# A change to a kernel

A Trainium2 kernel in Tile. Each change is traced through the code before it is run; then its result is given, and at the end why.

## The inputs

From the reference program:

~~~python
D_MODEL = 1024
BATCH = 1
SEQ = 1024
DEPTH = 1
DEC_BATCH = 8
DEC_SEQ = 8
PAST_LEN = 2048
PAGE_SIZE = 128
SSM_WIDTH = D_MODEL // 2
SSM_GROUP = 16
SSM_GROUPS = SSM_WIDTH // SSM_GROUP
SSM_STATE = 64
DT_MIN = 0.001
DT_MAX = 0.1
N_HEADS = 8
Q_LORA = 384
KV_LORA = 256
QK_NOPE = 64
QK_ROPE = 32
QK_HEAD = QK_NOPE + QK_ROPE
V_HEAD = 64
ROPE_THETA = 10000.0
ATTN_SCALE = QK_HEAD ** -0.5
Q_BLOCK = 128
D_FF = ((8 * D_MODEL // 3 + 255) // 256) * 256
PLE_DIM = 256
EPS = 1e-6
SPLIT_POINTS = (SSM_WIDTH,
                SSM_WIDTH + Q_LORA,
                SSM_WIDTH + Q_LORA + KV_LORA,
                SSM_WIDTH + Q_LORA + KV_LORA + QK_ROPE,
                SSM_WIDTH + Q_LORA + KV_LORA + QK_ROPE + D_MODEL)
D_IN = SPLIT_POINTS[-1] + D_MODEL
kernel_name = 'hybrid_s5_mla_decoder_step'
_first_inputs = setup_inputs
_narrow_inputs = setup_inputs
~~~

The reference program's inputs, by name, type and shape:

~~~text
x_prompt: float32 [1, 1024, 1024]
x_sample: float32 [8, 8, 1024]
p_prompt: float32 [1, 1, 1024, 256]
p_sample: float32 [1, 8, 8, 256]
cache_ckv: float32 [1, 160, 128, 256]
cache_kpe: float32 [1, 160, 128, 32]
state_ssm_re: float32 [1, 8, 32, 64]
state_ssm_im: float32 [1, 8, 32, 64]
page_table: int32 [8, 16]
norm_attn_g: float32 [1, 1024]
w_in: float32 [1, 1024, 3232]
q_norm_g: float32 [1, 384]
w_uq: float32 [1, 384, 8, 96]
kv_norm_g: float32 [1, 256]
w_uk: float32 [1, 256, 8, 64]
w_uv: float32 [1, 256, 8, 64]
q_norm_nope_g: float32 [1, 64]
q_norm_rope_g: float32 [1, 16]
k_norm_nope_g: float32 [1, 64]
k_norm_rope_g: float32 [1, 16]
ssm_lam_re: float32 [1, 32, 64]
ssm_lam_im: float32 [1, 32, 64]
ssm_log_dt: float32 [1, 32]
ssm_b_re: float32 [1, 32, 64, 16]
ssm_b_im: float32 [1, 32, 64, 16]
ssm_c_re: float32 [1, 32, 16, 64]
ssm_c_im: float32 [1, 32, 16, 64]
ssm_d: float32 [1, 512]
w_glu: float32 [1, 512, 512]
w_branch_a: float32 [1, 512, 1024]
w_branch_b: float32 [1, 512, 1024]
w_out: float32 [1, 1024, 1024]
norm_ffn_g: float32 [1, 1024]
w_gate: float32 [1, 1024, 2816]
w_up: float32 [1, 1024, 2816]
w_down: float32 [1, 2816, 1024]
norm_ple_g: float32 [1, 1024]
w_ple_gate: float32 [1, 1024, 1024]
w_ple: float32 [1, 256, 1024]
~~~

## The kernel

This version passes the check below. Parts that the changes do not touch are left out, as marked.

~~~python
import math
from collections import deque
from contextlib import ExitStack
import numpy as np
import concourse.bass as bass
import concourse.tile as tile
from concourse import mybir
from concourse._compat import with_exitstack
F32 = mybir.dt.float32
F32R = mybir.dt.float32r
I32 = mybir.dt.int32
AF = mybir.ActivationFunctionType
# ... lines 13 to 15 left out
DRAM = bass.MemoryType.DRAM
# ... lines 17 to 20 left out
NT = SEQ + NS
CH = ((0, 368), (368, 728), (728, 1088))
# ... lines 23 to 30 left out
FT = 22
FBLK = (4, 4, 4, 4, 3, 3)
# ... lines 33 to 38 left out
WRB = 2
# ... lines 40 to 58 left out
QKORD = (7, 6, 5, 4, 2, 3, 1, 0)
PTN = 4
NYP = (1, 2, 2)
ORD = 'stp'
PPG = 4
PPY = 24
LY = (1, 2)
LV = 2
PSL = 2
# ... lines 68 to 73 stand in the diff
        self.total = 0
        self.tags = {}
        self.live = {}
        self.n = 0
        self.grow(pool, n)
    def get(self, shape, dt=F32, name="t"):
        if not self.q:
            raise RuntimeError("arena full: " + " ".join(sorted(self.live.values())))
        tag = self.q.popleft()
        self.n += 1
        nm = f"{name}_{self.n}"
        t = tag[0].tile(list(shape), dt, name=nm, tag=tag[1])
        self.tags[id(t)] = (tag, t)
        self.live[id(t)] = name
        return t
    def free(self, *ts):
        for t in ts:
            if isinstance(t, (list, tuple)):
                self.free(*t)
                continue
            tag, _ = self.tags.pop(id(t))
            del self.live[id(t)]
            self.q.append(tag)
# ... lines 97 to 103 left out
def body(ctx, tc, I, O):
    nc = tc.nc
    V, A, G, PE, SP = nc.vector, nc.scalar, nc.gpsimd, nc.tensor, nc.sync
    ctx.enter_context(tc.manual_schedule())
    cp = ctx.enter_context(tc.tile_pool(name="const", bufs=1))
    wp = ctx.enter_context(tc.tile_pool(name="wp", bufs=2))
    dr = ctx.enter_context(tc.tile_pool(name="dram", bufs=1, space=DRAM))
    cnt = [0]
    def T(pool, shape, dt=F32, name="c", tag=None, **k):
        cnt[0] += 1
        nm = f"{name}{cnt[0]}"
        return pool.tile(list(shape), dt, name=nm, tag=tag or nm, **k)
    cst = T(cp, list(I["cst"].shape), name="cst")
# ... lines 117 to 133 left out
    gt = T(cp, list(I["gains"].shape), name="gains")
    SP.dma_start(gt, I["gains"])
    g_attn, g_ffn, g_ple = gt[:, 0:8], gt[:, 8:16], gt[:, 16:24]
    g_qn, g_kvn = gt[:, 24:27], gt[:, 27:29]
    g_qrope, g_krope, g_qnope, g_knope = (gt[:, 31 + i:32 + i] for i in range(4))
    g_k96 = gt[0:96, 29:30]
    ssm_d = gt[:, 35:39]
    Rt = T(cp, [128, NTT], name="Rt")
    fin = T(cp, [128, 32, 9], name="fin")
# ... lines 143 to 158 stand in the diff
            h = T(wp, [128, 8, 128], F32R, "wh", tag="wh")
            l = T(wp, [128, 8, 128], F32R, "wl", tag="wl")
            A.activation(h, r, AF.Copy)
            V.tensor_tensor(l, r, f(h), op=ALU.subtract)
            his[u], los[u] = h, l
            nxt["split"] = u + 1
            w_load()
    def w_block():
        b = nxt["blk"]
# ... lines 168 to 174 stand in the diff
        nxt["blk"] = -(-nxt["blk"] // 8) * 8
        w = w_block()
        u = nxt["blk"] // 8
        nxt["blk"] += 7
        return his[u].rearrange("p b c -> p (b c)"), los[u].rearrange("p b c -> p (b c)")
    side = []
    def spawn(gen, wait=0):
        side.append([gen, wait])
    def tick(n=1):
        for s in list(side):
            s[1] -= n
            if s[1] <= 0:
                try:
                    s[1] = next(s[0]) or 1
                except StopIteration:
                    side.remove(s)
    def drain():
        while side:
            tick(1000)
    sb = ctx.enter_context(tc.tile_pool(name="sb", bufs=1))
    S = Arena(sb, N_SLOTS)
    def split(hi, lo, x, g=None, leng=None):
        if g is None:
            A.activation(hi, x, AF.Copy)
            (leng or V).tensor_tensor(lo, x, f(hi), op=ALU.subtract)
        else:
            A.activation(hi, x, AF.Copy, scale=g)
            V.scalar_tensor_tensor(lo, x, g, f(hi), op0=ALU.mult, op1=ALU.subtract)
    def mm3(ps, xh, xl, first, last, w=None, chunks=CH, tk=True):
        wh, wl = w or w_block()
        for j, (a, b) in enumerate(((wh, xh), (wh, xl), (wl, xh))):
            for c, (c0, c1) in enumerate(chunks):
                PE.matmul(ps[c][:, :c1 - c0], a, b[:, c0:c1], start=first and j == 0, stop=last and j == 2)
        if tk:
            tick()
    def rsqrt(out, x, n, t1, t2):
        V.tensor_scalar(t1, x, 1.0 / n, EPS, op0=ALU.mult, op1=ALU.add)
        V.tensor_scalar(out.bitcast(I32), t1.bitcast(I32), -0.5, 1597463007.0, op0=ALU.mult, op1=ALU.add)
        for _ in range(3):
# ... lines 214 to 216 left out
    def rsqrt_pool(out, x, n, t1, t2):
        G.tensor_scalar(t1, x, 1.0 / n, EPS, op0=ALU.mult, op1=ALU.add)
        V.tensor_scalar(out.bitcast(I32), t1.bitcast(I32), -0.5, 1597463007.0, op0=ALU.mult, op1=ALU.add)
        for _ in range(3):
# ... lines 221 to 224 left out
    def small(shape, dt=F32):
        return T(cp, shape, dt, "sm", tag="sm%d" % int(np.prod(shape[1:])), bufs=2 if np.prod(shape[1:]) > 200 else 4)
    def token_sums(x, k, ind, n, y=1):
        h = S.get([k, NT], F32R, "sh")
        l = S.get([k, NT], F32R, "sl")
        A.activation(h, x, AF.Copy)
        V.tensor_tensor(l, x, f(h), op=ALU.subtract)
# ... lines 232 to 234 left out
        for t in range(NTT):
            for j, z in enumerate((h, l)):
                PE.matmul(p[:, t * n:t * n + n], z[:, TOK[t]:TOK[t] + 128], ind, start=j == 0, stop=j == 1)
        S.free(h, l)
        return p[:, :NTT * n].rearrange("p (t n) -> p t n", n=n)
    def run(gen):
        try:
            while True:
                next(gen)
        except StopIteration as e:
            return e.value
    def row_bcast(psget, cols, out):
        for t0, t1 in ((0, 4), (4, 8), (8, 9)):
            p = psget()
            for t in range(t0, t1):
                PE.transpose(p[:, (t - t0) * 128:(t - t0 + 1) * 128], cols[:, t:t + 1].to_broadcast([128, 128]), ident)
            if t0 < 8:
                A.activation(out[:, t0 * 128:t1 * 128], p, AF.Copy)
            else:
                A.activation(out[:, 1024:1088], p[:, 64:128], AF.Copy)
    def stats(acc, n, out, rb, y=(1, 1, 2)):
        V.tensor_tensor(acc[0], acc[0], acc[1], op=ALU.add)
        S.free(acc[1])
        yield y[0]
        p = yield from token_sums(acc[0], 128, onesr[:, 0:2], 2, y[1])
# ... lines 260 to 262 left out
    def sum_squares(k, x, acc):
        if k < 2:
            A.activation(acc[k], x, AF.Square)
        else:
            s = S.get([128, NT], name="sq")
            A.activation(s, x, AF.Square)
            (V if k % 2 == 0 else G).tensor_tensor(acc[k % 2], acc[k % 2], s, op=ALU.add)
            S.free(s)
    gaS = T(dr, [8, 128, NT], name="gaS")
    gbS = T(dr, [8, 128, NT], name="gbS")
    maS = T(dr, [8, 128, NT], name="maS")
    uS = T(dr, [4, 128, NT], name="uS")
    yS = T(dr, [4, 8, 16, 8, NCHK], name="yS")
    zS = T(dr, [4, 128, NT], name="zS")
    boS = T(dr, [4, 128, NT], name="boS")
    pM = ctx.enter_context(tc.tile_pool(name="psM", bufs=1, space=PSUM))
    psA = tc.tile_pool(name="psA", bufs=1, space=PSUM)
    pA = psA.__enter__()
    mi = [0]
    def d3():
        return [T(pA, [128, 512], F32, "d", tag="d", bufs=6) for _ in range(3)]
# ... lines 284 to 291 left out
    A.activation(warm, warm, AF.Copy)
    xh, xl = [], []
    acc = [S.get([128, NT], name="acc") for _ in range(2)]
    xs = []
    for k in range(8):
        x = S.get([128, NT], name="x")
        SP.dma_start(x, I["xT"][k])
# ... lines 299 to 301 left out
    SP.dma_start(cst, I["cst"])
    spA = S.get([128, 96 + 512], name="spA")
    SP.dma_start(spA, I["spA"])
    Bab = S.get([128, 2, 32, 16], name="Bab")
    SP.dma_start(Bab, I["Bab"])
    ps2 = [d3(), d3()]
    uraw = []
    def u_raw(m):
        t = S.get([128, NT], name="ur")
        for c, (c0, c1) in enumerate(CH):
            A.activation(t[:, c0:c1], ps2[m][c][:, :c1 - c0], AF.Copy)
        uraw.append(t)
    for k in range(8 + ULAG):
        if k < 8:
            h = S.get([128, NT], F32R, "xh")
            l = S.get([128, NT], F32R, "xl")
            if k == 1:
                w_split()
            split(h, l, xs[k], g_attn[:, k:k + 1])
            if k == 0:
                w_split()
            sum_squares(k, xs[k], acc)
            xh.append(h)
            xl.append(l)
            S.free(xs[k])
        for m, kk in ((0, k), (1, k - ULAG)):
            if 0 <= kk < 8:
                mm3(ps2[m], xh[kk], xl[kk], kk == 0, kk == 7, w=(his[m][:, kk], los[m][:, kk]), tk=False)
        if k == 7:
            for r, x in ((onesr, ones), (ind8r, ind8), (roper, ropeind)):
                A.activation(r, x, AF.Copy)
            Rb = S.get([128, NT], name="Rb")
            st_gen = stats(acc, 1024, Rt, Rb, AY)
            next(st_gen)
            u_raw(0)
            w_split()
            next(st_gen)
    u_raw(1)
    nxt["blk"] = 16
    spawn(st_gen, AY[0])
    def mtile(evac):
        ps = d3()
        for k in range(8):
            mm3(ps, xh[k], xl[k], k == 0, k == 7)
        evac(ps)
    def ev_gate(m, dst):
        def ev(ps):
            t = S.get([128, NT], name="gt")
            for c, (c0, c1) in enumerate(CH):
                V.tensor_tensor(t[:, c0:c1], ps[c][:, :c1 - c0], Rb[:, c0:c1], op=ALU.mult)
            o = S.get([128, NT], name="go")
            A.activation(o, t, AF.Sigmoid)
            G.dma_start(dst[m], o)
            S.free(t, o)
        return ev
    def u_store(m, src):
        t = S.get([128, 8, NCHK], name="u")
        for c, (c0, c1) in enumerate(CH):
            V.tensor_tensor(t[:, :, c0 // 8:c1 // 8].rearrange("p s j -> p j s"),
                            src[c].rearrange("p (j s) -> p j s", s=8),
                            Rb[:, c0:c1].rearrange("p (j s) -> p j s", s=8), op=ALU.mult)
        G.dma_start(uS[m].rearrange("p (s j) -> p s j", s=8), t)
        S.free(t)
    def ev_u(m):
        def ev(ps):
            if m == 2:
                for i in range(2):
                    u_store(i, [uraw[i][:, c0:c1] for c0, c1 in CH])
                    S.free(uraw[i])
            u_store(m, [ps[c][:, :c1 - c0] for c, (c0, c1) in enumerate(CH)])
        return ev
    Cab = S.get([128, 2, 32, 16], name="Cab")
    SP.dma_start(Cab, I["Cab"])
    SM = {}
    def ssm_tables():
        lamr, lami, ldt = spA[:, 0:32], spA[:, 32:64], spA[:, 64:96]
        tn = [0]
        tp = [S.get([128, 32, 32], name="tiny") for _ in range(2)]
# ... lines 380 to 388 left out
        def frac(p):
            k = tiny()
            V.tensor_scalar(k, p, MAGIC, MAGIC, op0=ALU.add, op1=ALU.subtract)
            return tt(p, k, ALU.subtract)
        def fine_exp(out, x, sh):
            b = [S.get(sh, name="fe") for _ in range(4)]
# ... lines 395 to 398 left out
            V.tensor_scalar(k, k, MAGIC, None, op0=ALU.subtract)
# ... lines 400 to 417 left out
        thl = tt(th, thh, ALU.subtract)
# ... lines 419 to 422 left out
        def ts(a, c):
# ... lines 424 to 426 left out
        s1 = frac(ts(thh, I1))
        s2 = frac(ts(thl, I1))
        s3 = frac(ts(thh, I2))
        rest = tt(ts(thl, I2), ts(thh, I3), ALU.add)
        tot = tt(tt(tt(s1, s2, ALU.add), s3, ALU.add), rest, ALU.add)
        t1h = tiny()
        V.tensor_scalar(t1h, tot, 3072.0, 3072.0, op0=ALU.add, op1=ALU.subtract)
        t1l = tt(tt(tt(tt(s1, t1h, ALU.subtract), s2, ALU.add), s3, ALU.add), rest, ALU.add)
        b3 = [128, 32, 33]
        jb = jmul[:, None, :].to_broadcast(b3)
        ph = S.get(b3, name="ph")
        kk = S.get(b3, name="kk")
        st = S.get(b3, name="st")
        ct = S.get(b3, name="ct")
        yield 1
        def wrap():
            V.tensor_scalar(kk, ph, MAGIC, MAGIC, op0=ALU.add, op1=ALU.subtract)
            V.tensor_tensor(ph, ph, kk, op=ALU.subtract)
        G.tensor_tensor(ph, jb, t1h[:, :, None].to_broadcast(b3), op=ALU.mult)
# ... lines 446 to 450 left out
        V.tensor_tensor(ph, ph, kk2, op=ALU.add)
# ... lines 452 to 454 left out
        V.tensor_scalar(ph2, ph, 0.25, None, op0=ALU.add)
        V.tensor_scalar(kk2, ph2, MAGIC, MAGIC, op0=ALU.add, op1=ALU.subtract)
        G.tensor_tensor(ph2, ph2, kk2, op=ALU.subtract)
        yield 2
        A.activation(st, ph, AF.Sin, scale=TWO_PI)
        A.activation(ct, ph2, AF.Sin, scale=TWO_PI)
# ... lines 461 to 472 left out
        V.tensor_scalar(Prs, Pr, sgn, None, op0=ALU.mult)
        V.tensor_scalar(Pin, Pi, -1.0, None, op0=ALU.mult)
        V.tensor_scalar(PiS, Pi, nsgn, None, op0=ALU.mult)
# ... lines 476 to 485 left out
        V.tensor_scalar(f2, fi, nsgn, None, op0=ALU.mult)
# ... lines 487 to 489 left out
        BB = S.get([128, 2, 32, 16], name="BB")
# ... lines 491 to 499 left out
        SM.update(st=st, ct=ct, pw=pw, pw2=pw2, BB=BB, Pr=Pr, Pi=Pi, Prs=Prs, Pin=Pin, PiS=PiS, pm=pm)
    def ssm_block(q):
        g0 = 8 * q
        gs = slice(g0, g0 + 8)
        Pr, Prs, Pin, PiS, pm, BB, st, ct = (SM[k] for k in ("Pr", "Prs", "Pin", "PiS", "pm", "BB", "st", "ct"))
# ... lines 505 to 519 left out
        by = [128, 8, 8, 16]
        G.tensor_tensor(Y, BB[:, 0, gs, None, :].to_broadcast(by), Pr[:, gs, 0:8, None].to_broadcast(by), op=ALU.mult)
        V.tensor_tensor(Y2, BB[:, 1, gs, None, :].to_broadcast(by), PiS[:, gs, 0:8, None].to_broadcast(by), op=ALU.mult)
        V.tensor_tensor(Y, Y, Y2, op=ALU.add)
# ... lines 524 to 555 left out
        G.tensor_tensor(Tc, Ac, Bc, op=ALU.mult)
        V.tensor_tensor(t1, As, Bs, op=ALU.mult)
        V.tensor_tensor(Tc, Tc, t1, op=ALU.subtract)
        G.tensor_tensor(Ts, As, Bc, op=ALU.mult)
        V.tensor_tensor(t2, Ac, Bs, op=ALU.mult)
        V.tensor_tensor(Ts, Ts, t2, op=ALU.add)
# ... lines 562 to 583 left out
        V.tensor_tensor(t1, t1, t2, op=ALU.add)
# ... lines 585 to 600 left out
        V.tensor_tensor(e1, e1, e2, op=ALU.add)
# ... lines 602 to 652 left out
        for c, (c0, c1) in enumerate(CH):
# ... lines 654 to 668 left out
        for c, (c0, c1) in enumerate(CH):
# ... lines 670 to 684 left out
        V.tensor_tensor(r2, Rt, Rt, op=ALU.mult)
        V.tensor_tensor(r2, r2, pq[:, :, 0], op=ALU.mult)
        rsqrt(F1, r2, 384, small([128, NTT]), small([128, NTT]))
        V.tensor_tensor(F1, F1, Rt, op=ALU.mult)
        V.tensor_tensor(F2, F1, F1, op=ALU.mult)
# ... lines 690 to 721 left out
    def k_rotary():
# ... lines 723 to 728 left out
        V.tensor_tensor(r, x, cs[0], op=ALU.mult)
        G.tensor_tensor(sw, sw, cs[1], op=ALU.mult)
        yield 2
        V.tensor_tensor(r, r, sw, op=ALU.add)
# ... lines 733 to 736 left out
        hx = S.get([8, 512], name="hexp")
# ... lines 738 to 741 left out
        A.activation(x, r, AF.Copy, scale=g_krope[0:48])
# ... lines 743 to 758 left out
    drain()
# ... lines 760 to 767 left out
        ps = d3()
        for c, (c0, c1) in enumerate(CH):
# ... lines 770 to 772 left out
        for c, (c0, c1) in enumerate(CH):
            A.activation(row[:, c0:c1], ps[c][:8, :c1 - c0], AF.Copy)
        S.free([x[0] for x in sqs])
# ... lines 776 to 784 left out
    def sq_split(x, ind):
        k = x.shape[0]
        hl = [S.get([k, NT], F32R, "sq") for _ in range(2)]
# ... lines 788 to 792 left out
        ps = d3()
# ... lines 794 to 797 left out
        for c, (c0, c1) in enumerate(CH):
# ... lines 799 to 829 left out
        split(h, l, x, leng=G)
# ... lines 831 to 839 left out
        A.activation(Qh, q, AF.Copy, scale=g_qnope)
# ... lines 841 to 843 left out
        V.scalar_tensor_tensor(Ql, q, g_qnope, f(Qh), op0=ALU.mult, op1=ALU.subtract)
# ... lines 845 to 849 left out
        G.tensor_tensor(Kl, kk, f(Kh), op=ALU.subtract)
# ... lines 851 to 856 left out
        for hh_, ts in ((2 * m + 1, odd), (2 * m, even)):
# ... lines 858 to 907 left out
        ps = d3()
# ... lines 909 to 912 left out
        for c, (c0, c1) in enumerate(CH):
# ... lines 914 to 931 left out
    G.tensor_scalar(rq, rq, SCALE, 1.0, op0=ALU.mult, op1=ALU.mult)
# ... lines 933 to 935 left out
    psC = tc.tile_pool(name="psC", bufs=1, space=PSUM, reuse_waits="tile")
# ... lines 937 to 939 left out
    def p_set(j):
        P = [S.get([128, 1024], name="P") for _ in range(4)]
# ... lines 942 to 963 left out
    def qk(h, i):
# ... lines 965 to 968 left out
        for c0 in range(0, n, 512):
# ... lines 970 to 976 left out
        for _ in range(QKLAG):
            yield
        P = Pt[h % 2][i]
# ... lines 980 to 983 left out
    def pv(h, g, kt):
        last = 4 * g + 3
# ... lines 986 to 988 left out
        c0 = max(kt - 4 * g, 0) * 128
# ... lines 990 to 996 left out
        hl = ptb[ptn[0] % PTN]
        ptn[0] += 1
        split(hl[:, 0, c0:], hl[:, 1, c0:], p[:, c0:])
        for _ in range(PVLAG):
# ... lines 1001 to 1039 left out
        for _ in range(len(active)):
# ... lines 1041 to 1061 left out
    def d_prep():
# ... lines 1063 to 1077 left out
        for k in range(2):
# ... lines 1079 to 1083 left out
            A.activation(qtil[:, k].rearrange("p b h q -> p h b q"), p.rearrange("p (h b q) -> p h b q", h=8, b=8), AF.Copy)
        S.free(wT)
        wuA = S.get([128, 2, 2, 256], F32R, name="wuA")
        split(wuA[:, :, 0], wuA[:, :, 1], wuk[:, :, 0:256])
        yield 1
        WB = [S.get([128, 2, 384], F32R, "WB") for _ in range(2)]
        for k in range(2):
            split(WB[k][:, 0, 64:320], WB[k][:, 1, 64:320], wuk[:, k, 256:512])
# ... lines 1092 to 1098 left out
        G.tensor_tensor(qrs[32:64], qf, f(qrs)[0:32], op=ALU.subtract)
# ... lines 1100 to 1102 left out
        DP.update(wuA=wuA, WB=WB, qtil=qtil, qrs=qrs, knew=knew)
        yield DPW[2]
        DP.update(olat=S.get([128, 2, NH, NB, NQ], name="olat"), sqt=S.get([128, 2, 2, 256], name="sqd"))
# ... lines 1106 to 1119 left out
    def chain(b, q=1):
        s, ms, kss, _ = st_.pop(b)
# ... lines 1122 to 1132 left out
        PE.transpose(p[0:64, 0:128], mx, ident)
# ... lines 1134 to 1137 left out
        PE.transpose(p[:, 0:64], m2.to_broadcast([64, 128]), ident[0:64, 0:64])
        V.tensor_tensor(s, s, p[:, None, 0:64].to_broadcast([128, NBLK, 64]), op=ALU.subtract)
# ... lines 1140 to 1142 left out
        PP = []
        def weights(j):
            PP.append(S.get([128, 8, 128], F32R, "PP"))
            split(PP[j][:, :, 0:64], PP[j][:, :, 64:128], s[:, 8 * j:8 * j + 8], leng=G)
        weights(0)
        pn = ppn[b % 2]
        split(pn[:, 0:64], pn[:, 64:128], s[:, 16])
# ... lines 1150 to 1155 left out
        def pv(i):
            if i < NPAGE:
                st, mv = PP[i // 8][:, i % 8], nat[i // 2][:, :, i % 2]
            else:
                st, mv = pn, cnat.rearrange("p j k c -> p j (k c)")
            for j in range(2):
                PE.matmul(o[:, 0:256], st, mv[:, j], start=i == 0 and j == 0, stop=i == NBLK - 1 and j == 1)
        for g in range(8 + NLAG):
            if g < 8:
                n = S.get([128, 2, 2, 256], F32R, "nat")
                x = rawN[4 * b + g // 2][:, 2 * (g % 2):2 * (g % 2) + 2]
                split(n[:, 0], n[:, 1], x, leng=V if q > 1 and g % LV else G)
                nat.append(n)
                if g % 2:
                    S.free(rawN.pop(4 * b + g // 2))
# ... lines 1171 to 1183 left out
        PE.matmul(p[:, 0:1], sm.rearrange("p a c -> p (a c)"), ones[:, 0:1], start=True, stop=True)
# ... lines 1185 to 1187 left out
        A.activation(ob, o[:, 0:256], AF.Copy, scale=rs)
        yield CW[7] * q
        p = m1("mA") if b >= NB - 2 else T(pD, [128, 512], F32, "c", tag="c", bufs=1)
        for k in range(2):
            PE.matmul(p[:, k * 64:(k + 1) * 64], ob[:, k * 128:(k + 1) * 128], fold, start=True, stop=True)
        A.activation(DP["olat"][:, :, :, b, :], p[:, 0:128].rearrange("p (k h q) -> p k h q", k=2, h=8), AF.Copy)
    def pair_split(g):
# ... lines 1195 to 1197 left out
        ra = rawT.pop(g)
        t = S.get([128, 2, 2, 256], F32R, "T")
        split(t[:, 0], t[:, 1], ra[:, :, 0:256])
        if i == 0:
            s = S.get([128, NBLK, 64], name="s")
            sk = small([128, 64])
            SP.dma_start(sk, I["smask"][:, 64 * b:64 * b + 64])
            st_[b] = (s, small([128, NPAGE, 8]), small([128, NPAGE]), sk)
            cs = slice(320 * (b % 2), 320 * (b % 2) + 64)
            for k in range(2):
                w = DP["WB"][k]
                split(w[:, 0, cs], w[:, 1, cs], DP["qtil"][:, k, b].rearrange("p h q -> p (h q)"))
# ... lines 1210 to 1212 left out
        A.activation(ks, kr, AF.Copy)
        V.tensor_tensor(ks[64:128], kr[64:128], f(ks)[64:128], op=ALU.subtract)
        kq = T(cp, [128, 2, 32], name="kq", tag="kq", bufs=2)
# ... lines 1216 to 1219 left out
    for h in range(-1, NH):
        if h == NH - 2:
            spawn(d_prep(), DPW[0])
# ... lines 1223 to 1225 left out
        if h < 0:
            drain()
            S.free(ch, cl)
            p_set(1)
            ptb.extend(S.get([128, 2, 512], F32R, "pt") for _ in range(PTN))
        if h + 1 < NH:
            S.free(HT[h + 1])
        if h < 5 and h % 2:
            spawn(pair_prep((h + 1) // 2 + 1), 1)
    while active:
        step()
    drain()
    S.free(Vt, Pa[1], Px, ptb)
    psC.__exit__(None, None, None)
    psD = tc.tile_pool(name="psD", bufs=1, space=PSUM, reuse_waits="tile")
    pD = psD.__enter__()
    def score(b, th, tl, kk, pa=None):
        p = T(pD, [128, 512], F32, "b", tag="b", bufs=3)
        wc = slice(64 * (b % 2), 64 * (b % 2) + 320)
        wq = slice(320 * (b % 2), 320 * (b % 2) + 64)
        qc = slice(256 * (b % 2), 256 * (b % 2) + 64)
        for k in range(2):
            for j, (a, w) in enumerate(((th, 0), (th, 1), (tl, 0))):
                first = k == 0 and j == 0
                st = a[:, k * 128:(k + 1) * 128]
                if pa is not None:
                    PE.matmul(pa, st, wuA[:, k, w], start=first, stop=k == 1 and j == 2)
                    PE.matmul(p[:, 0:320], st, WB[k][:, w, wc], start=first, stop=False)
                else:
                    PE.matmul(p[:, qc], st, WB[k][:, w, wq], start=first, stop=False)
        PE.matmul(p[:, qc], kk, qrs[:, b], start=False, stop=True)
        return p[:, qc], p[:, 64 - 64 * (b % 2):320 - 64 * (b % 2)]
    pas = {}
    def page(n):
        b, i = divmod(n, NPAGE)
        s, ms, _, sk = st_[b]
        t, ks = tts[n // 2], kss_[n // 4]
        if n % 2 == 0:
            pas[0] = T(pD, [128, 512], F32, "a", tag="a", bufs=2)
        pa = pas[0][:, 256 * (n % 2):256 * (n % 2) + 256]
        pq, pk = score(b, t[:, 0, i % 2], t[:, 1, i % 2], ks[:, i % 4], pa)
        if i % 2 == 1:
            S.free(tts.pop(n // 2))
        if i % 4 == 3:
            S.free(kss_.pop(n // 4))
# ... lines 1271 to 1275 left out
        A.activation(s[:, i], pq, AF.Copy)
        if i == NPAGE - 1:
            pq, _ = score(b, cnew[:, 0].rearrange("p k t -> p (k t)"), cnew[:, 1].rearrange("p k t -> p (k t)"), knew)
# ... lines 1279 to 1282 left out
            spawn(chain(b) if b < NB - 1 else last_chain(), 1)
    zh, zl, bh, bl = [], [], [], []
    def load_split(src, hs, ls, n, nk=4):
        xs = []
        for k in range(nk):
            xs.append(S.get([128, NT], name="x"))
            SP.dma_start(xs[k], src[k])
        yield n
        for k in range(nk):
            hs.append(S.get([128, NT], F32R, "h"))
            ls.append(S.get([128, NT], F32R, "l"))
            split(hs[k], ls[k], xs[k])
            S.free(xs[k])
            yield 1
    peS = T(dr, [8, 128, NT], name="peS")
# ... lines 1298 to 1300 left out
    def d_end():
        olat = DP["olat"]
        wuv = S.get([128, 2, 512], name="wuv")
        SP.dma_start(wuv, I["wuv"])
        yield 3
        p = m1()
        for h in range(NH):
            for k in range(2):
                PE.matmul(p[0:64, h * 64:(h + 1) * 64], wuv[:, k, h * 64:(h + 1) * 64],
                          olat[:, k, h].rearrange("p b q -> p (b q)"), start=k == 0, stop=k == 1)
        bos = S.get([64, 512], name="bos")
        A.activation(bos, p[0:64], AF.Copy)
# ... lines 1313 to 1316 left out
        yield from load_split(boS, bh, bl, 4)
    ppn.extend(T(cp, [128, 128], F32R, name="ppn", tag=t) for t in ("idr", "cmr"))
    wuA, WB, qrs, knew, sqt = (DP[k] for k in ("wuA", "WB", "qrs", "knew", "sqt"))
    sqb = [sqt[:, 0], sqt[:, 1]]
    for n in range(NP):
        page_load(n + PLD)
        g = page(n)
        next(g)
        for o in ORD:
            if o == "p" and n % 2 == 0 or o == "P" and n % 2 == 1:
# ... lines 1327 to 1329 left out
            if o == "t":
                tick()
        active.append(g)
        if n == NP - ZPRE:
            spawn(load_split(zS, zh, zl, 2), 1)
# ... lines 1335 to 1337 left out
    psE = tc.tile_pool(name="psE", bufs=1, space=PSUM, reuse_waits="tile")
    pA = psE.__enter__()
    ah, al = [], []
    for m in range(4):
        z = S.get([128, NT], name="z")
        SP.dma_start(z, zS[m])
        ps = d3()
        for k in range(4):
            mm3(ps, zh[k], zl[k], k == 0, k == 3)
# ... lines 1347 to 1349 left out
        for c, (c0, c1) in enumerate(CH):
            A.activation(s[:, c0:c1], ps[c][:, :c1 - c0], AF.Sigmoid)
        V.tensor_tensor(s, s, z, op=ALU.mult)
        split(h, l, s)
        ah.append(h)
        al.append(l)
        S.free(s, z)
    S.free(zh, zl)
    def branch(m, xh_, xl_, gsrc):
        gate = S.get([128, NT], name="gate")
        SP.dma_start(gate, gsrc[m])
        ps = d3()
        for k in range(4):
            mm3(ps, xh_[k], xl_[k], k == 0, k == 3)
# ... lines 1364 to 1386 stand in the diff
        ma = S.get([128, NT], name="ma")
        SP.dma_start(ma, maS[m])
        t = branch(m, bh, bl, gbS)
        V.tensor_tensor(t, t, ma, op=ALU.add)
        h = S.get([128, NT], F32R, "mh")
        l = S.get([128, NT], F32R, "ml")
        split(h, l, t)
        mh.append(h)
# ... lines 1395 to 1402 stand in the diff
            A.activation(a, x, AF.Square)
            acc.append(a)
        else:
            s = S.get([128, NT], name="sq")
# ... lines 1407 to 1419 stand in the diff
        ps = d3()
        for k in range(8):
            mm3(ps, mh[k], ml[k], k == 0, k == 7)
# ... lines 1423 to 1493 stand in the diff
    pe = []
    def pe_load():
        if len(pe) < 8:
            t = S.get([128, NT], name="pe")
            SP.dma_start(t, peS[len(pe)])
            pe.append(t)
    def gate_mm(m):
        ps = d3()
        for k in range(8):
            mm3(ps, xh[k], xl[k], k == 0, k == 7)
        return ps
    for _ in range(3):
        pe_load()
    first = [gate_mm(m) for m in range(2)]
    drain()
    for m in range(8):
        t = S.get([128, NT], name="t")
        ws = [w_block() for _ in range(8)] if m == 7 else None
        ps = first[m] if m < 2 else d3() if ws else gate_mm(m)
        chunks = CH if ws is None else ((0, 416), (416, 832), (832, NT))
        for c, (c0, c1) in enumerate(chunks):
            cs = slice(c0, c1)
            if ws:
                for k in range(8):
                    mm3(ps[c:c + 1], xh[k], xl[k], k == 0, k == 7, w=ws[k], chunks=chunks[c:c + 1])
            V.tensor_tensor(t[:, cs], ps[c][:, :c1 - c0], Rb[:, cs], op=ALU.mult)
            A.activation(t[:, cs], t[:, cs], AF.Sigmoid)
            (V if ws else G).tensor_tensor(t[:, cs], t[:, cs], pe[m][:, cs], op=ALU.mult)
            V.tensor_tensor(t[:, cs], t[:, cs], xr[m][:, cs], op=ALU.add)
# ... lines 1523 to 1526 left out
def _consts():
# ... lines 1528 to 1538 left out
    cols.append(ind.reshape(128, 32))
# ... lines 1540 to 1560 left out
    return cst, np.stack([cos, sin]), m.reshape(128, -1).astype(np.float32), hexp
def _blocks(w, ncols=128):
    k, m = w.shape
    return w.reshape(k // 128, 128, m // 128, 128).transpose(2, 0, 1, 3).reshape(-1, 128, 128)
def _pack(i):
# ... lines 1566 to 1570 left out
    cat = np.concatenate
    a["xT"] = np.ascontiguousarray(cat([i["x_prompt"][0], i["x_sample"].reshape(NS, 1024)], 0).T.reshape(8, 128, NT))
    a["pT"] = np.ascontiguousarray(cat([i["p_prompt"][0, 0], i["p_sample"][0].reshape(NS, 256)], 0).T.reshape(2, 128, NT))
    w_in = i["w_in"][0]
    z16 = np.zeros((1024, 16), np.float32)
    kr = w_in[:, 1152:1184]
    kr = cat([kr[:, :16], z16, kr[:, 16:], z16, kr[:, 16:], z16, kr[:, :16], z16], 1)
    uq = i["w_uq"][0]
    uv = i["w_uv"][0].reshape(2, 128, 4, 128).transpose(0, 2, 1, 3).reshape(-1, 128, 128)
    st = [_blocks(w_in[:, 0:512]), _blocks(w_in[:, 2208:3232]), _blocks(w_in[:, 1184:2208]),
          _blocks(w_in[:, 896:1152]), _blocks(kr), _blocks(w_in[:, 512:896]),
# ... lines 1582 to 1598 stand in the diff
    a["wuk"] = np.ascontiguousarray(i["w_uk"][0].reshape(2, 128, 512).transpose(1, 0, 2))
    a["wuv"] = np.ascontiguousarray(i["w_uv"][0].reshape(2, 128, 512).transpose(1, 0, 2))
    a["wukT"] = np.ascontiguousarray(i["w_uk"][0].transpose(2, 1, 0))
    g = lambda n: i[n][0]
    cols = [g("norm_attn_g").reshape(8, 128).T, g("norm_ffn_g").reshape(8, 128).T, g("norm_ple_g").reshape(8, 128).T,
            g("q_norm_g").reshape(3, 128).T, g("kv_norm_g").reshape(2, 128).T]
    kr_g, qr_g = g("k_norm_rope_g"), g("q_norm_rope_g")
    z32 = np.zeros(32, np.float32)
    cols.append(cat([g("k_norm_nope_g"), kr_g, kr_g, z32])[:, None])
    cols.append(cat([z32, z32, z32, z32])[:, None])
# ... lines 1609 to 1612 left out
    cols.append(g("ssm_d").reshape(4, 128).T)
    a["gains"] = np.ascontiguousarray(cat(cols, 1))
    dup = lambda x, y: cat([x, y], 0)
    lr, li = g("ssm_lam_re").T, g("ssm_lam_im").T
    ld = np.tile(g("ssm_log_dt")[None, :], (128, 1))
    hr = i["state_ssm_re"][0].transpose(2, 1, 0).reshape(64, 256)
    hi = i["state_ssm_im"][0].transpose(2, 1, 0).reshape(64, 256)
    a["spA"] = np.ascontiguousarray(cat([dup(lr, lr), dup(li, li), ld, dup(hr, hi), dup(hi, hr)], 1))
    br, bi = g("ssm_b_re").transpose(1, 0, 2), g("ssm_b_im").transpose(1, 0, 2)
    cr, ci = g("ssm_c_re").transpose(2, 0, 1), g("ssm_c_im").transpose(2, 0, 1)
    a["Bab"] = np.ascontiguousarray(np.stack([dup(br, bi), dup(bi, br)], 1))
    a["Cab"] = np.ascontiguousarray(np.stack([dup(cr, ci), dup(ci, cr)], 1))
    a["pt"] = np.ascontiguousarray(i["page_table"].reshape(1, 128))
    c = i["cache_ckv"][0]
    kp = i["cache_kpe"][0]
    npool = c.shape[0]
    cT = c.transpose(0, 2, 1).reshape(npool, 2, 128, 128).transpose(0, 2, 1, 3).reshape(npool, 128, 256)
    kT = np.tile(kp.transpose(0, 2, 1), (1, 4, 1))
# ... lines 1631 to 1648 stand in the diff
    from concourse.bass_utils import run_bass_kernel_spmd as _run
    nc = _bacc.Bacc("TRN2", target_bir_lowering=False, num_devices=1)
    arrays, ins, outs = {}, {}, {}
    for name, a in _pack(inputs).items():
        arrays[f"in_{name}_dram"] = a
        ins[name] = nc.dram_tensor(f"in_{name}_dram", a.shape, mybir.dt.from_np(a.dtype), kind="ExternalInput").ap()
    for name, shape in _DRAM_OUTS.items():
        outs[name] = nc.dram_tensor(f"out_{name}_dram", shape, F32, kind="ExternalOutput").ap()
    with tile.TileContext(nc) as tc:
# ... lines 1658 to 1660 left out
    y = y.reshape(1024, NT).T
    ckv = ckv.reshape(256, NT).T
    kpe = kpe.reshape(32, NT).T
    re, im = ssm[:64].transpose(2, 1, 0), ssm[64:].transpose(2, 1, 0)
    c = np.ascontiguousarray
    return (c(y[:SEQ])[None], c(y[SEQ:]).reshape(NB, NQ, 1024),
            c(ckv[:SEQ])[None, None], c(kpe[:SEQ])[None, None],
            c(re[:1])[None], c(im[:1])[None],
            c(ckv[SEQ:]).reshape(1, NB, NQ, 256), c(kpe[SEQ:]).reshape(1, NB, NQ, 32),
            c(re[1:])[None], c(im[1:])[None])
~~~

## The check

Each version is built for the chip and then run in the instruction-level simulator with its race detector on. The run must end, and the outputs must be finite and agree with the reference within bounds. A version can fail by a data race, a semaphore race, a deadlock, NaN or inf, wrong values, a read of memory that it has not written, or a refusal by the build. The simulator fills memory that was never written with NaN and refuses most reads of bytes that still belong to an earlier tile. Tile gives a tile its slot at its first write; tiles of one tag take their slots in the order in which the code first writes them, while other ready work may be reordered; a deadlock over slots is found when the kernel is built.

## Change 1, to the kernel above

~~~diff
--- before.py
+++ after.py
@@ -68,6 +68,11 @@
 PLD = 9
 NLAG = 3
 NLD = 2
+HT2 = NT // 2
+HT4 = NT // 4
+U_FF = 51
+U_DN = U_FF + 2 * FT
+PROD = ((1, "a", 1), (2, "b", 1), (6, "a", 0), (5, "c", 1), (7, "a", 0), (3, "c", 0), (4, "a", 0))
 class Arena:
     def __init__(self, pool, n):
         self.q = deque()
@@ -143,16 +148,16 @@
     wsrc = I["wstream"]
     NU = wsrc.shape[0]
     raws, his, los = {}, {}, {}
-    nxt = {"load": 0, "split": 0, "blk": 0}
+    nxt = {"load": 0, "split": 0, "blk": 0, "end": U_FF}
     def w_load():
         u = nxt["load"]
-        if u < NU and u < nxt["split"] + WRB:
+        if u < nxt["end"] and u < nxt["split"] + WRB:
             raws[u] = T(wp, [128, 8, 128], F32, "wr", tag="wr", bufs=WRB)
             SP.dma_start(raws[u], wsrc[u])
             nxt["load"] = u + 1
     def w_split():
         u = nxt["split"]
-        if u < NU:
+        if u < nxt["end"]:
             while nxt["load"] <= u:
                 w_load()
             r = raws.pop(u)
@@ -168,7 +173,7 @@
         nxt["blk"] = b + 1
         u, i = divmod(b, 8)
         if i == 0:
-            while nxt["split"] <= min(u + 1, NU - 1):
+            while nxt["split"] <= min(u + 1, nxt["end"] - 1):
                 w_split()
         return his[u][:, i, :], los[u][:, i, :]
     def w_unit():
@@ -1364,23 +1369,11 @@
         for c, (c0, c1) in enumerate(CH):
             V.tensor_tensor(gate[:, c0:c1], ps[c][:, :c1 - c0], gate[:, c0:c1], op=ALU.mult)
         return gate
-    ph, pl = [], []
-    spawn(load_split(I["pT"], ph, pl, 4, 2), PPY)
     for m in range(8):
         t = branch(m, ah, al, gaS)
         G.dma_start(maS[m], t)
         S.free(t)
     S.free(ah, al)
-    for m in range(8):
-        ps = d3()
-        for k in range(2):
-            mm3(ps, ph[k], pl[k], k == 0, k == 1)
-        t = S.get([128, NT], name="pe")
-        for c, (c0, c1) in enumerate(CH):
-            A.activation(t[:, c0:c1], ps[c][:, :c1 - c0], AF.Copy)
-        SP.dma_start(peS[m], t)
-        S.free(t)
-    S.free(ph, pl)
     drain()
     mh, ml = [], []
     for m in range(8):
@@ -1395,8 +1388,10 @@
         ml.append(l)
         S.free(t, ma)
     S.free(bh, bl)
-    xr, xh, xl = [], [], []
+    xr = []
     acc = []
+    xS = T(dr, [8, 128, NT], name="xS")
+    hS = T(dr, [FT, 128, NT], name="hS")
     def sumsq(k, x):
         if k < 2:
             a = S.get([128, NT], name="acc")
@@ -1407,13 +1402,8 @@
             A.activation(s, x, AF.Square)
             (V if k % 2 == 0 and not SQE else G).tensor_tensor(acc[k % 2], acc[k % 2], s, op=ALU.add)
             S.free(s)
-    def norm_in(k, x, g):
-        h = S.get([128, NT], F32R, "xh")
-        l = S.get([128, NT], F32R, "xl")
-        split(h, l, x, g[:, k:k + 1])
-        xh.append(h)
-        xl.append(l)
-        sumsq(k, x)
+    ph, pl = [], []
+    spawn(load_split(I["pT"], ph, pl, 4, 2), PPY)
     for m in range(8):
         x = S.get([128, NT], name="x")
         SP.dma_start(x, I["xT"][m])
@@ -1423,71 +1413,214 @@
         for c, (c0, c1) in enumerate(CH):
             V.tensor_tensor(x[:, c0:c1], ps[c][:, :c1 - c0], x[:, c0:c1], op=ALU.add)
         xr.append(x)
-        if m < 5:
-            norm_in(m, x, g_ffn)
+        SP.dma_start(xS[m], x)
+        sumsq(m, x)
     S.free(mh, ml)
-    for m in range(5, 8):
-        norm_in(m, xr[m], g_ffn)
+    drain()
     Rt2 = T(cp, [128, NTT], name="Rt2")
-    hh, hl = {}, {}
     Rb = S.get([128, NT], name="Rb")
     spawn(stats(acc, 1024, Rt2, Rb, SY[0:3]), 1)
-    def gu_tile(t):
-        a = S.get([128, NT], name="ga")
-        u = S.get([128, NT], name="gu")
-        def gemm():
-            ps = d3()
-            for k in range(8):
-                mm3(ps, xh[k], xl[k], k == 0, k == 7)
-            return ps
-        def scaled(dst, ps):
-            for c, (c0, c1) in enumerate(CH):
-                V.tensor_tensor(dst[:, c0:c1], ps[c][:, :c1 - c0], Rb[:, c0:c1], op=ALU.mult)
-        pg = gemm()
-        if t == 0:
-            pu = gemm()
+    rg, ru, W = {}, {}, {}
+    ops = {i: [] for i in range(1, 8)}
+    def ff_load(t):
+        if t < FT:
+            rg[t] = T(wp, [128, 8, 128], F32, "rg", tag="wr", bufs=WRB)
+            SP.dma_start(rg[t], wsrc[U_FF + 2 * t])
+            ru[t] = T(wp, [128, 8, 128], F32, "ru", tag="wh")
+            SP.dma_start(ru[t], wsrc[U_FF + 2 * t + 1])
+    def ff_weights(t):
+        if t >= FT:
+            return
+        g, u = rg.pop(t), ru.pop(t)
+        s = T(wp, [128, 2, 4, 128], F32, "ws", tag="wl")
+        a11, a12, a21, a22 = g[:, 0:4], g[:, 4:8], u[:, 0:4], u[:, 4:8]
+        def put(i, x):
+            w = W[t, i] = S.get([128, 2, 4, 128], F32R, "w")
+            split(w[:, 0], w[:, 1], x)
+        put(1, a11)
+        yield
+        put(2, a12)
+        yield
+        V.tensor_tensor(s[:, 0], a21, a22, op=ALU.add)
+        V.tensor_tensor(s[:, 1], s[:, 0], a11, op=ALU.subtract)
+        put(6, s[:, 1])
+        yield
+        put(5, s[:, 0])
+        yield
+        V.tensor_tensor(a21, a11, a21, op=ALU.subtract)
+        put(7, a21)
+        yield
+        V.tensor_tensor(a12, a12, s[:, 1], op=ALU.subtract)
+        put(3, a12)
+        yield
+        put(4, a22)
+        ff_load(t + 2)
+        yield
+    def ff_tokens():
+        xq = list(xr)
+        h = [(x[:, 0:HT2], x[:, HT2:NT]) for x in xq]
+        q = [(*h[2 * p], *h[2 * p + 1]) for p in range(4)]
+        def put(i, x):
+            o = S.get([128, 2, HT2], F32R, "o")
+            split(o[:, 0], o[:, 1], x)
+            ops[i].append(o)
+        for p in range(4):
+            for m in (2 * p, 2 * p + 1):
+                V.scalar_tensor_tensor(xq[m], xq[m], g_ffn[:, m:m + 1], Rb, op0=ALU.mult, op1=ALU.mult)
+            put(1, q[p][0])
+            put(2, q[p][2])
+            yield 1
+        S.free(Rb)
+        for p, (b11, b12, b21, b22) in enumerate(q):
+            V.tensor_tensor(b11, b12, b11, op=ALU.subtract)
+            G.tensor_tensor(b12, b22, b12, op=ALU.subtract)
+            put(3, b22)
+            V.tensor_tensor(b22, b22, b11, op=ALU.subtract)
+            put(6, b22)
+        yield 1
+        for p in range(4):
+            put(5, q[p][0])
+        yield 1
+        for p in range(4):
+            put(7, q[p][1])
+            S.free(xq[2 * p])
+        yield 1
+        for p, (b11, b12, b21, b22) in enumerate(q):
+            V.tensor_tensor(b21, b21, b22, op=ALU.subtract)
+            put(4, b21)
+            S.free(xq[2 * p + 1])
+        yield 1
+    for m in range(8):
+        ps = d3()
+        for k in range(2):
+            mm3(ps, ph[k], pl[k], k == 0, k == 1)
+        t = S.get([128, NT], name="pe")
+        for c, (c0, c1) in enumerate(CH):
+            A.activation(t[:, c0:c1], ps[c][:, :c1 - c0], AF.Copy)
+        SP.dma_start(peS[m], t)
+        S.free(t)
+        if m == 4:
+            ff_load(0)
             drain()
-        scaled(a, pg)
-        A.activation(a, a, AF.Silu)
+            toks = ff_tokens()
+            wts = ff_weights(0)
+            for _ in range(2):
+                next(wts)
+        if m >= 4:
+            next(toks)
+    S.free(ph, pl)
+    ff_load(1)
+    xr = []
+    f0s = [sum(FBLK[:i]) for i in range(len(FBLK))]
+    hh, hl = {}, {}
+    def h_load(d):
+        for t in range(f0s[d], f0s[d] + FBLK[d]):
+            x = S.get([128, NT], name="hx")
+            SP.dma_start(x, hS[t])
+            yield 4
+            hh[t] = S.get([128, NT], F32R, "hh")
+            hl[t] = S.get([128, NT], F32R, "hl")
+            split(hh[t], hl[t], x)
+            S.free(x)
+            yield 2
+    for t in range(FT):
+        last = t == FT - 1
+        bank = {}
+        for i in "abc":
+            bank[i] = [T(pA, [128, 512], F32, "d", tag="d", bufs=6)[:, 0:HT4] for _ in range(2)]
+        a, b, c_ = bank["a"], bank["b"], bank["c"]
+        P = S.get([128, 2, HT2], name="P")
+        gt_ = S.get([128, 2, HT2], name="G")
+        sl = [slice(HT4 * c, HT4 * c + HT4) for c in range(2)]
         if t:
-            pu = gemm()
-        scaled(u, pu)
-        V.tensor_tensor(u, u, a, op=ALU.mult)
-        hh[t] = S.get([128, NT], F32R, "hh")
-        hl[t] = S.get([128, NT], F32R, "hl")
-        split(hh[t], hl[t], u)
-        S.free(a, u)
-    f0s = [sum(FBLK[:i]) for i in range(len(FBLK))]
-    def down(d):
-        ts = list(range(f0s[d], f0s[d] + FBLK[d]))
+            wts = wnext
+        wnext = ff_weights(t + 1)
+        for n, (i, bk, opens) in enumerate(PROD):
+            if t == 0 and n == 0:
+                next(wts)
+                next(toks)
+            w = W.pop((t, i))
+            for c in range(2):
+                for p in range(4):
+                    for j, (wj, xj) in enumerate(((0, 0), (0, 1), (1, 0))):
+                        PE.matmul(bank[bk][c], w[:, wj, p, :], ops[i][p][:, xj, sl[c]],
+                                  start=bool(opens and p == 0 and j == 0), stop=p == 3 and j == 2,
+                                  skip_group_check=not opens)
+            S.free(w)
+            if last:
+                S.free(ops[i])
+                if n == 1:
+                    for m in range(8):
+                        xr.append(S.get([128, NT], name="x"))
+                        SP.dma_start(xr[m], xS[m])
+                    nxt.update(load=U_DN, split=U_DN, blk=8 * U_DN, end=NU)
+                    spawn(h_load(0), 1)
+                    w_split()
+                elif n > 1:
+                    tick(4)
+            if t == 0:
+                if n in (1, 2, 3):
+                    next(toks)
+                if n < 4:
+                    next(wts)
+                for _ in range((0, 0, 0, 0, 0, 2, 4)[n]):
+                    next(wnext, 0)
+            elif n == 0:
+                next(wts, 0)
+            else:
+                next(wnext, 0)
+            if i == 1:
+                for c in range(2):
+                    A.activation(P[:, 0, sl[c]], a[c], AF.Copy)
+            elif i == 2:
+                for c in range(2):
+                    V.tensor_tensor(gt_[:, 0, sl[c]], b[c], P[:, 0, sl[c]], op=ALU.add)
+                A.activation(gt_[:, 0], gt_[:, 0], AF.Silu)
+            elif i == 6:
+                for c in range(2):
+                    A.activation(P[:, 1, sl[c]], a[c], AF.Copy)
+            elif i == 5:
+                for c in range(2):
+                    A.activation(P[:, 0, sl[c]], c_[c], AF.Copy)
+            elif i == 7:
+                for c in range(2):
+                    V.tensor_tensor(P[:, 0, sl[c]], a[c], P[:, 0, sl[c]], op=ALU.add)
+            elif i == 3:
+                for c in range(2):
+                    V.tensor_tensor(gt_[:, 1, sl[c]], c_[c], P[:, 1, sl[c]], op=ALU.add)
+                A.activation(gt_[:, 1], gt_[:, 1], AF.Silu)
+                G.tensor_tensor(gt_[:, 1], gt_[:, 1], P[:, 0], op=ALU.mult)
+                S.free(P)
+            else:
+                for c in range(2):
+                    V.tensor_tensor(gt_[:, 0, sl[c]], a[c], gt_[:, 0, sl[c]], op=ALU.mult)
+                SP.dma_start(hS[t], gt_.rearrange("p a n -> p (a n)"))
+                S.free(gt_)
+    drain()
+    def norm_in(k, x, g):
+        h = S.get([128, NT], F32R, "xh")
+        l = S.get([128, NT], F32R, "xl")
+        split(h, l, x, g[:, k:k + 1])
+        xh.append(h)
+        xl.append(l)
+        sumsq(k, x)
+    xh, xl = [], []
+    acc.clear()
+    for d, nf in enumerate(FBLK):
+        ts = list(range(f0s[d], f0s[d] + nf))
+        if d + 1 < len(FBLK):
+            spawn(h_load(d + 1), 1)
         for m in range(8):
             ps = d3()
             for i, t in enumerate(ts):
                 mm3(ps, hh[t], hl[t], i == 0, i == len(ts) - 1)
             for c, (c0, c1) in enumerate(CH):
                 V.tensor_tensor(xr[m][:, c0:c1], ps[c][:, :c1 - c0], xr[m][:, c0:c1], op=ALU.add)
+            if d == len(FBLK) - 1:
+                norm_in(m, xr[m], g_ple)
+        drain()
         for t in ts:
             S.free(hh.pop(t), hl.pop(t))
-    order = ffn_order()
-    for kind, n in order[:-1]:
-        (gu_tile if kind == "g" else down)(n)
-        if kind == "g" and n == FT - 1:
-            S.free(xh, xl)
-    assert order[-1] == ("d", len(FBLK) - 1)
-    xh, xl = [], []
-    acc = []
-    d = len(FBLK) - 1
-    ts = list(range(f0s[d], f0s[d] + FBLK[d]))
-    for m in range(8):
-        ps = d3()
-        for i, t in enumerate(ts):
-            mm3(ps, hh[t], hl[t], i == 0, i == len(ts) - 1)
-        for c, (c0, c1) in enumerate(CH):
-            V.tensor_tensor(xr[m][:, c0:c1], ps[c][:, :c1 - c0], xr[m][:, c0:c1], op=ALU.add)
-        norm_in(m, xr[m], g_ple)
-    for t in ts:
-        S.free(hh.pop(t), hl.pop(t))
-    S.free(Rb)
     Rt3 = T(cp, [128, NTT], name="Rt3")
     Rb = S.get([128, NT], name="Rb")
     spawn(stats(acc, 1024, Rt3, Rb, SY[3:6]), 1)
@@ -1582,17 +1715,16 @@
           _blocks(i["w_uk"][0].reshape(256, 512)),
           _blocks(uq[:, :, 64:80].reshape(384, 128)), _blocks(uq[:, :, 80:96].reshape(384, 128)),
           _blocks(uq[:, :, :64].reshape(384, 512)), np.zeros((6, 128, 128), np.float32), uv,
-          _blocks(i["w_glu"][0]), _blocks(i["w_branch_a"][0]), _blocks(i["w_ple"][0]), _blocks(i["w_branch_b"][0]), _blocks(i["w_out"][0])]
+          _blocks(i["w_glu"][0]), _blocks(i["w_branch_a"][0]), _blocks(i["w_branch_b"][0]), _blocks(i["w_out"][0]), _blocks(i["w_ple"][0])]
     wg, wu, wd = (_blocks(i[k][0]) for k in ("w_gate", "w_up", "w_down"))
-    wg, wu = wg.reshape(FT, 8, 128, 128), wu.reshape(FT, 8, 128, 128)
+    half = [0, 2, 4, 6, 1, 3, 5, 7]
+    wg, wu = wg.reshape(FT, 8, 128, 128)[:, half], wu.reshape(FT, 8, 128, 128)[:, half]
     wd = wd.reshape(8, FT, 128, 128)
-    gu = [cat([wg[t], wu[t]], 0) for t in range(FT)]
-    dn, f0 = [], 0
+    st += [cat([wg[t], wu[t]], 0) for t in range(FT)]
+    f0 = 0
     for n in FBLK:
-        dn.append(wd[:, f0:f0 + n].reshape(-1, 128, 128))
+        st.append(wd[:, f0:f0 + n].reshape(-1, 128, 128))
         f0 += n
-    for kind, n in ffn_order():
-        st.append(gu[n] if kind == "g" else dn[n])
     st += [_blocks(i["w_ple_gate"][0])]
     blk = cat(st, 0)
     a["wstream"] = np.ascontiguousarray(blk.reshape(-1, 8, 128, 128).transpose(0, 2, 1, 3))
@@ -1631,18 +1763,6 @@
     a["recN"] = np.ascontiguousarray(c.reshape(npool * 128, 256))
     a["recT"] = np.ascontiguousarray(cat([cT, kp, kT], 2).reshape(npool * 128, 416))
     return a
-def ffn_order():
-    ends, t = [], 0
-    for n in FBLK:
-        t += n
-        ends.append(t)
-    out, d = [], 0
-    for t in range(FT):
-        out.append(("g", t))
-        while d < len(ends) and t >= min(ends[d], FT - 1):
-            out.append(("d", d))
-            d += 1
-    return out
 _DRAM_OUTS = {"y": (8, 128, NT), "ckv": (2, 128, NT), "kpe": (2, 16, NT), "ssm": (128, 32, 9)}
 def kernel(**inputs):
     import concourse.bacc as _bacc
~~~

### Trace

1. Hunks in order.
   - Constants: HT2=544, HT4=272, U_FF=51, U_DN=95, PROD.
   - Weight stream: `nxt["end"]` replaces NU as the limit in `w_load`, `w_split` and `w_block`.
   - The pe product loop (8 × `d3`, store to `peS`) moves from before branch b to after the `w_out` loop. The `pT` load moves too.
   - New DRAM tiles xS and hS. `x` is stored to `xS[m]`, and `norm_in` is dropped there.
   - The FFN becomes seven half-size products per tile. Weights use tags wr, wh and wl. Operands sit in arena slots, and six "d" banks are used per tile.
   - Down-projection reads `hS` back through `h_load`. `_pack` reorders blocks, and `ffn_order` goes.

2. Is U_FF right? Blocks before the gate/up weights: 32+64+64+16+8+24 = 208; w_uk 8 → 216; rope 3+3 → 222; nope 12 → 234; zeros 6 → 240; uv 8 → 248; glu 16 → 264; branch a 32 → 296; branch b 32 → 328; out 64 → 392; ple 16 → 408. 408/8 = 51. Then 44 units give 95, 22 units of down give 117, and 8 of ple_gate give 125. The stream order glu, a, b, out, ple equals the new order of use. Down blocks are m-major then t, as `for m … for t in ts` reads them. Counts agree.

3. Is the algebra right? `half` puts even k blocks first, so a11/a12 are gate on even/odd k and a21/a22 are up. q[p] is (x[2p] halves, x[2p+1] halves), so b11, b12 are even k and b21, b22 odd k.
   - Weights: s0=a21+a22, s1=s0-a11, op7=a11-a21, op3=a12-s1, op4=a22.
   - Tokens: b11←b12-b11=T1; b12←b22-b12=T3; op3=b22; b22←b22-T1=T2; op6=T2; op5=T1; op7=T3; b21←b21-T2, the negative of Winograd's T4.
   - Bank a holds P1, then P1+P6=U2, then U2+P7=U3, then U3-P4=C21. Bank b holds P2. Bank c holds P5, then P5+P3.
   - gt0=silu(P1+P2)=silu(C11). P1-half=U2. P0=P5, then U3+P5=C22. gt1=silu(P5+P3+U2)=silu(C12), times C22. gt0 times C21 last. The changed sign is matched by an addition in the bank. Correct for both token halves.

4. Is each operand made before its product at t=0? `wts` gets 2 nexts at m==4 (ops 1, 2), one at n=0 before the product (6), then n=0: 5, n=1: 7, n=2: 3, n=3: 4 plus `ff_load(2)`. That is seven yields for seven nexts. `toks` gets four at m=4..7 (ops 1, 2), one at n=0 (3, 6), then 5, 7, 4 at n=1..3: eight yields for eight nexts. Use order 1,2,6,5,7,3,4 always finds its entry, and no bare `next` runs off the end.

5. Middle trip, t=10. n=0 runs the seventh step of `ff_weights(10)`, giving op 4 and `ff_load(12)`. n=1..6 give 1,2,6,5,7,3 of t=11. rg[11] was loaded by weights(9) at t=9, n=0. At t=0, `(0,0,0,0,0,2,4)[n]` also gives six. At t=21, `ff_weights(22)` returns at once and `next(wnext, 0)` absorbs it.

6. Slots of wr, wh, wl (two each). ru[0] follows his[49], whose last reader is block 7 at m=3, before the load at m==4. ru[1] follows his[50], read until m=7; `ff_load(1)` stands after that loop. rg[t+2] is loaded after `put(4, a22)`, the last read of that pair. At t=21, n=1, `w_split` loads and splits unit 95 and loads 96; rg/ru[20] and [21] are fully consumed by n=0. The first down `w_block` has blk=760, i=0, and splits 96. Every wait points backwards in the code.

7. Does the arena run out? N_SLOTS is in left-out lines, so a lower bound comes from the old FFN: at tile 4, xr 8 + xh/xl 16 + Rb 1 + a,u 2 + hh/hl 10 = 37. New steady state: ops 28 + P and gt 2 + W 6 = 36, since `S.free(w)` precedes each new `put`. At t=0, n=3: 28+3+2 = 33, plus xr being freed pair by pair, below 37. At t=21, n=1: ops 20 + W 5 + 2 + xr 8 = 35. Down: 8+8+8+1 = 25, last block 8+6+16+2+1 = 33. mh loop: 16+8+2+1+6 = 33. It fits.

8. Are the largest tiles within a slot? [128,2,4,128] is 4096 bytes per partition, and [128,2,544] is 4352, equal to NT×4. The wp tags keep their 4096 bytes.

9. PSUM. 272 fp32 is 1088 bytes, one bank each; six "d" tiles fill the six buffers. First writes go a, a, b, b, c, c, the order of allocation. `start` is true only at p==0, j==0 of products 1, 2, 5. The Trainium skill's PSUM page has a matmul without `first_mm` add where the bit is set, and product 1 set it over the same 272 columns and 128 partitions; nothing else opens that bank before product 4. ACT and DVE reads leave the bits alone. Can product 6 overtake the ACT copy of bank a? Both touch one tile, so Tile orders them. `skip_group_check=not opens` covers a reopened stopped group; that the keyword exists is not shown by the printed lines.

10. Engine rules. GpSimd sees only SBUF operands: b12/b22, gt_[:,1]/P[:,0]. Each DVE operation has at most one PSUM input. All start at partition 0.

11. The in-place token update. `V.scalar_tensor_tensor(xq[m], xq[m], g_ffn…, Rb, …)` overwrites x, which the `xS[m]` store and the square also read; these are tracked reads of the same tile. Is Rb complete? `drain()` at m==4 finishes `stats` before `toks` starts, and `S.free(Rb)` comes after all eight uses. `list(xr)` is evaluated at the first `next(toks)`, before `xr = []`. `acc.clear()` comes after that stats generator has ended, and its tiles are freed there (line partly left out).

12. DRAM reads. `xr[m]` comes from `xS[m]`, written long before. `h_load(0)` reads hS[0..2] while t=21 runs and hS[3] in the `drain()` after it; hS[19..21] are read only when d=4 spawns `h_load(5)`. Store and load of one Tile-managed DRAM tile are ordered by semaphore, not by the SP queue. Token order in `"p a n -> p (a n)"` is 0..1087.

13. Moved pe loop. Its ph, pl are complete through the `drain()` after the mh loop. The removed loop supplied ticks for `d_end`; the remaining `drain()` before branch b still completes bh, bl.

14. Precision. Sums of two or three weights or tokens are formed in fp32 and then split high/low; cancellation costs small factors only. The bounds are not printed.

15. Weighing. No fault was found. The riskiest access is the reopened accumulation in banks a and c, closed by the single `start` and by product 1 and product 5 covering the same columns. Residual risk is the unseen slot count, tolerance and the group-check keyword. The forecast is a pass.

Verdict before the run: it passes the check (chance of passing: 84 in 100).

### Result

The version passed the check. It also gave the right result on a Trainium2 chip.

## Why change 1 passed

A near version deadlocked:

~~~text
DeadlockException: Deadlock detected!
Tile d1132_13415 (needed by I-13418, InstMatmult from kernel.py::212) is waiting for a slot of tag 'd' of pool 'psE' (bufs=6); all of that tag's slots are held by d1124_13358, d1125_13359, d1126_13360, d1129_13389, d1130_13390, d1131_13391.
Tile rg1122_13354 (needed by I-13355, InstDMACopy from kernel.py::1428) is waiting for a slot of tag 'wr' of pool 'wp' (bufs=2); all of that tag's slots are held by rg1120_13350, wr1113_13179.
If the tiles on a line above must be live at the same time, raise bufs= for their tag or give some of them another tag.
  line 1776, in kernel: with tile.TileContext(nc) as tc:
~~~

From that version to this one:

~~~diff
--- before.py
+++ after.py
@@ -73,5 +73,5 @@
 U_FF = 51
 U_DN = U_FF + 2 * FT
-PROD = ((1, "a", 1, 0), (2, "b", 1, 1), (6, "a", 0, 0), (5, "c", 1, 0), (7, "a", 0, 0), (3, "c", 0, 1), (4, "a", 0, 1))
+PROD = ((1, "a", 1), (2, "b", 1), (6, "a", 0), (5, "c", 1), (7, "a", 0), (3, "c", 0), (4, "a", 0))
 class Arena:
     def __init__(self, pool, n):
@@ -1491,6 +1491,4 @@
             S.free(xq[2 * p + 1])
         yield 1
-    ff_load(0)
-    ff_load(1)
     for m in range(8):
         ps = d3()
@@ -1503,4 +1501,5 @@
         S.free(t)
         if m == 4:
+            ff_load(0)
             drain()
             toks = ff_tokens()
@@ -1511,4 +1510,5 @@
             next(toks)
     S.free(ph, pl)
+    ff_load(1)
     xr = []
     f0s = [sum(FBLK[:i]) for i in range(len(FBLK))]
@@ -1536,5 +1536,5 @@
             wts = wnext
         wnext = ff_weights(t + 1)
-        for n, (i, bk, opens, closes) in enumerate(PROD):
+        for n, (i, bk, opens) in enumerate(PROD):
             if t == 0 and n == 0:
                 next(wts)
@@ -1545,5 +1545,6 @@
                     for j, (wj, xj) in enumerate(((0, 0), (0, 1), (1, 0))):
                         PE.matmul(bank[bk][c], w[:, wj, p, :], ops[i][p][:, xj, sl[c]],
-                                  start=bool(opens and p == 0 and j == 0), stop=bool(closes and p == 3 and j == 2))
+                                  start=bool(opens and p == 0 and j == 0), stop=p == 3 and j == 2,
+                                  skip_group_check=not opens)
             S.free(w)
             if last:
~~~

The easiest place to break was the handover of tags "wr" and "wh" (two slots each) from the stream to `ff_load`. After the `w_out` loop, raw unit 50 is still unsplit. Its split comes in the pe loop at m=0, inside `w_block`, and `his[49]` is read until m=3. The version keeps `ff_load(0)` at `if m == 4:` and `ff_load(1)` after `S.free(ph, pl)`, so each load takes a slot whose readers already stand earlier in the code.

The near version called both before the loop. Its message shows rg1122 waiting for "wr", held by rg1120 and wr1113; wr1113 is likely raw unit 50. Its split, likely tiles 1127 and 1128, needs a "wh" slot. `ru` of the first load and `his[49]` hold both, and the second `ru` is ahead in tag order. The ACT copies that empty d1124 to d1126 and d1129 to d1131 are issued behind that split, so d1132 (m=2) finds all six "d" slots held. The m=3 matmuls that would free `his[49]` are then never reached. The "wh" link is likely, since the message names only "d" and "wr".

The message fits it but does not state it.

The trace in hindsight. The forecast was right. Step 6 decided it: it placed `ff_load(0)` after the m=3 reads of `his[49]` and `ff_load(1)` after the m=7 reads of `his[50]`. It left out the "wr" half, where raw unit 50 is split at m=0, before either load. Step 7 overcounts with "16+8+2+1+6=33": `load_split` with two tiles holds at most 5 slots, because `S.free(xs[k])` follows each split, so the sum is at most 32. The other counts of step 7 hold on recount. Step 14 is wrong to speak of sums of two or three: product 3's weights (a12-a21-a22+a11) and product 4's tokens (b21-b22+b12-b11) each combine four terms. The result settles the open doubts on slot total, bounds and the `skip_group_check` keyword. The value of N_SLOTS, for which step 7 took a lower bound of 37 from the removed FFN lines, and part of step 11 stand in left-out lines.

To carry over. When a new load borrows a rotating tag from a prefetching stream, find the last prefetched tile and the last reader of each slot, and check that both stand earlier in the code than the new first write, including the copies queued behind them that free PSUM.
